# A change to a kernel

A Trainium2 kernel in Tile for eight cores. Each change is traced through the code before it is run; then its result is given, and at the end why.

## The inputs

From the reference program:

~~~python
D_MODEL = 1024
BATCH = 1
SEQ = 2048
DEPTH = 1
HEAD_DIM = 64
D_DIFF = D_MODEL // 2
D_DIL = D_MODEL - D_DIFF
DIFF_V_DIM = 2 * HEAD_DIM
N_HEADS_DIFF = D_DIFF // DIFF_V_DIM
N_HEADS_DIL = D_DIL // HEAD_DIM
D_MIX = D_DIFF + D_DIL
D_IN = 3 * D_DIFF + 3 * D_DIL
DIL_PATTERNS = ((128, 1), (512, 4), (2048, 16))
DIL_BLOCK = 64
Q_BLOCK = 128
D_FF = 4 * D_MODEL
D_PLE = 256
ROPE_THETA = 10000.0
NORM_EPS = 1e-6
SUBLN_EPS = 1e-5
NEG_INF = -1e30
kernel_name = "hybrid_diffattn_dilated_encoder_layer"
_drawn_inputs = setup_float32
def setup_float32(seed: int = 0) -> dict:
    key = jax.random.key(0)
    ks = jax.random.split(key, 20)
    f32 = jnp.float32
    nrm = lambda k, shape, s: jax.random.normal(k, shape, f32) * s
    gain = lambda k, shape: 1.0 + 0.05 * jax.random.normal(k, shape, f32)
    return {
        "x": jax.random.normal(ks[0], (BATCH, SEQ, D_MODEL), f32),
        "p": jax.random.normal(ks[1], (DEPTH, BATCH, SEQ, D_PLE), f32),
        "w_in": nrm(ks[2], (DEPTH, D_MODEL, D_IN), D_MODEL ** -0.5),
        "w_out": nrm(ks[3], (DEPTH, D_MIX, D_MODEL), D_MIX ** -0.5),
        "g_mix": gain(ks[4], (DEPTH, D_MODEL)),
        "lambda_q1": nrm(ks[5], (DEPTH, HEAD_DIM), 0.1),
        "lambda_k1": nrm(ks[6], (DEPTH, HEAD_DIM), 0.1),
        "lambda_q2": nrm(ks[7], (DEPTH, HEAD_DIM), 0.1),
        "lambda_k2": nrm(ks[8], (DEPTH, HEAD_DIM), 0.1),
        "g_subln": gain(ks[9], (DEPTH, DIFF_V_DIM)),
        "g_mlp": gain(ks[10], (DEPTH, D_MODEL)),
        "w_up": nrm(ks[11], (DEPTH, D_MODEL, D_FF), D_MODEL ** -0.5),
        "w_down": nrm(ks[12], (DEPTH, D_FF, D_MODEL), 0.5 * D_FF ** -0.5),
        "g_ple": gain(ks[13], (DEPTH, D_MODEL)),
        "w_ple_gate": nrm(ks[14], (DEPTH, D_MODEL, D_MODEL), D_MODEL ** -0.5),
        "w_ple_proj": nrm(ks[15], (DEPTH, D_PLE, D_MODEL), D_PLE ** -0.5),
        "g_final": gain(ks[16], (D_MODEL,)),
    }
def setup_float32(seed=0):
    import zlib
    import numpy as np
    out = dict(_drawn_inputs(seed))
    spreads = {}
    factors = {'lambda_q1': 8.0, 'lambda_k2': 3.149, 'g_ple': 7.338}
    for name, (base, spread) in spreads.items():
        noise = np.random.default_rng([zlib.crc32(name.encode()), seed]).standard_normal(out[name].shape)
        drawn = base * np.exp(spread * noise) if base else spread * noise
        out[name] = __import__('jax').numpy.asarray(drawn.astype(out[name].dtype))
    for name, factor in factors.items():
        out[name] = (out[name] * factor).astype(out[name].dtype)
    return out
def setup_inputs():
    return {k: jnp.asarray(v).astype(jnp.bfloat16) for k, v in setup_float32(0).items()}
~~~

## The kernel

This version passes the check below.

~~~python
import math
import numpy as np
import ml_dtypes
import concourse.bass as bass
import concourse.tile as tile
from concourse import mybir
BF = mybir.dt.bfloat16
F = mybir.dt.float32
ACT = mybir.ActivationFunctionType
ALU = mybir.AluOpType
AX = mybir.AxisListType
RG = [list(range(8))]
S = 2048
D = 1024
def input_shard_spec():
    return {
        "x": (None, ("core_a", "core_b", "hbm"), None),
        "p": (None, None, ("core_a", "core_b", "hbm"), None),
    }
def _tables():
    bf = ml_dtypes.bfloat16
    inv = 10000.0 ** (-np.arange(0, 64, 2, dtype=np.float32) / 64.0)
    ang = np.arange(S, dtype=np.float32)[None, :] * inv[:, None]
    cos, sin = np.cos(ang), np.sin(ang)
    cosT = np.concatenate([cos] * 4, axis=0)
    sinT = np.concatenate([-sin, sin, -sin, sin], axis=0)
    big = np.float32(3.3e38)
    pp = np.arange(128)[:, None]
    c = np.arange(256)[None, :]
    m = np.where((c >= pp) & (c <= pp + 128), big, 0.0)
    ma = np.concatenate([m[:, 128:256], m[:, 0:128], m, m, m], axis=1)
    m16 = np.where(np.abs(pp - np.arange(128)[None, :]) <= 64, big, 0.0)
    misc = np.concatenate([np.eye(128), m16, ma], axis=1)
    return (
        np.concatenate([cosT, sinT], axis=0).astype(np.float32).astype(bf),
        misc.astype(np.float32).astype(bf),
    )
def kernel(tc, ins, outs):
    nc = tc.nc
    trig_np, misc_np = _tables()
    trig = nc.inline_tensor(trig_np, name="trig")
    misc_d = nc.inline_tensor(misc_np, name="misc_tab")
    pid = nc.gpsimd.partition_id()
    KB = 1024
    from contextlib import ExitStack
    with ExitStack() as st:
        ov = st.enter_context(tc.sbuf_pool(name="ov", bufs=1))
        sb = st.enter_context(tc.sbuf_pool(name="sb", bufs=1))
        wk = st.enter_context(tc.sbuf_pool(name="wk", bufs=2))
        sm = st.enter_context(tc.sbuf_pool(name="sm", bufs=4))
        pb = st.enter_context(tc.psum_pool(name="pb", bufs=2))
        po = st.enter_context(tc.psum_pool(name="po", bufs=4))
        dr = st.enter_context(tc.tile_pool(name="dr", bufs=1, space=bass.MemoryType.DRAM))
        loads = []
        def wload(out, in_):
            i = nc.sync.dma_start(out=out, in_=in_)
            loads.append(i)
            if len(loads) > 2:
                tc.add_manual_dep(
                    i.ins, loads[-3].ins.name,
                    mybir.DependencyInfo(mybir.DependencyClass.Sync, mybir.DependencyReason.DATA),
                    reason="bounded prefetch",
                )
            return i
        xin = sb.tile([128, 2, D], BF, name="xin")
        for c in range(2):
            nc.sync.dma_start(out=xin[:, c, :], in_=ins["x"][0, 128 * c:128 * c + 128, :])
        misc = sb.tile([128, 1280], BF, name="misc")
        nc.scalar.dma_start(out=misc[:, 0:128], in_=misc_d[:, 0:128])
        ident, m16, ma = misc[:, 0:128], misc[:, 128:256], misc[:, 256:1280]
        growa = ov.tile([8, 128], BF, name="growa", offset=121 * KB)
        grow = ov.tile([32, 128], BF, name="grow", offset=122 * KB)
        nc.vector.memset(grow[:], 0.0)
        nc.scalar.dma_start(out=growa[:], in_=ins["g_mix"][0, :].rearrange("(k p) -> k p", p=128))
        cs = sb.tile([128, 2, 256], BF, name="cs")
        nc.gpsimd.dma_start(out=cs[:], in_=trig[:, bass.ds(pid * 256, 256)].rearrange("(a p) t -> p a t", a=2))
        win = {}
        order = [("kd", 512), ("qd", 0), ("kg", 2048), ("qg", 1536), ("vd", 1024), ("vg", 2560)]
        for i, (n, c0) in enumerate(order):
            t = ov.tile([128, 8, 512], BF, name=f"win_{n}", offset=8 * KB * i)
            win[n] = t
            wload(t[:], ins["w_in"][0, :, c0:c0 + 512].rearrange("(k p) n -> p k n", p=128))
        nc.sync.dma_start(out=grow[0:8, :], in_=ins["g_mlp"][0, :].rearrange("(k p) -> k p", p=128))
        nc.sync.dma_start(out=grow[8:16, :], in_=ins["g_ple"][0, :].rearrange("(k p) -> k p", p=128))
        nc.sync.dma_start(out=grow[16:17, :], in_=ins["g_subln"][0:1, :])
        nc.sync.dma_start(out=misc[:, 128:1280], in_=misc_d[:, 128:1280])
        lamv = ov.tile([128, 4, 64], BF, name="lamv", offset=117 * KB)
        for i, n in enumerate(["lambda_q1", "lambda_q2", "lambda_k1", "lambda_k2"]):
            nc.sync.dma_start(out=lamv[:, i, :], in_=ins[n][0, :].partition_broadcast(128))
        gfin = sb.tile([128, D], BF, name="gfin")
        nc.sync.dma_start(out=gfin[:], in_=ins["g_final"][:].partition_broadcast(128))
        prow = ov.tile([128, 2, 256], BF, name="prow", offset=116 * KB)
        nc.sync.dma_start(out=prow[:], in_=ins["p"][0, 0].rearrange("(c p) e -> p c e", c=2))
        RX, RO, R4 = 128 * KB, 136 * KB, 64 * KB
        w_gate = sb.tile([128, 8, D], BF, name="w_gate_s")
        w_ple = ov.tile([128, 2, D], BF, name="w_ple_s", offset=RX + 4 * KB)
        wload(w_ple[:], ins["w_ple_proj"][0].rearrange("(k p) n -> p k n", p=128))
        for hh in range(2):
            wload(w_gate[:, 4 * hh:4 * hh + 4, :], ins["w_ple_gate"][0, 512 * hh:512 * hh + 512, :].rearrange("(k p) n -> p k n", p=128))
        o = RO
        def at(shape, name, dt=BF, **kw):
            nonlocal o
            t = ov.tile(shape, dt, name=name, offset=o, **kw)
            n = 2 if dt == BF else 4
            for d in shape[1:]:
                n *= d
            o += (n + 31) // 32 * 32 * kw.get("bufs", 1)
            return t
        sK = at([64, 8, 2, 256], "sK")
        sQ = at([64, 8, 2, 2, 64], "sQ")
        sV = at([128, 8, 2, 130], "sV")
        o_end = o
        o = R4
        o_sDk = o
        sDk = at([64, 8, 256], "sDk")
        o_sDq = o
        sDq = at([64, 8, 256], "sDq")
        sVd = at([128, 8, 2, 64], "sVd")
        rVd = at([128, 16, 64], "rVd")
        Kd = at([65, 2560], "Kd")
        Qd = at([65, 2048], "Qd")
        V1 = at([128, 17, 128], "V1")
        V4 = at([128, 5, 4, 128], "V4")
        V16 = at([128, 16, 128], "V16")
        assert o <= 99 * KB, o
        o = 99 * KB
        rK = at([65, 8, 2, 256], "rK")
        rQ = at([65, 8, 2, 2, 64], "rQ")
        rV = at([128, 8, 2, 130], "rV")
        o_pt = max(o, 116 * KB)
        assert o_pt + 12 * KB <= RX, o
        nc.vector.memset(sV[:, :, :, 128:130], 1.0)
        nc.vector.memset(rK[64:65, :, :, :], 1.0)
        nc.vector.memset(rQ[64:65, :, :, :, :], 0.0)
        nc.vector.memset(Kd[64:65, :], 0.0)
        nc.vector.memset(Kd[64:65, 256:2304], 1.0)
        zt = ov.tile([128, 2, 64], BF, name="zt", offset=120 * KB)
        nc.vector.memset(zt[:], 0.0)
        vpad = dr.tile([2560, 64], BF, name="vpad")
        nc.sync.dma_start(out=vpad[0:256, :].rearrange("(t p) d -> p t d", p=128), in_=zt[:])
        nc.sync.dma_start(out=vpad[2304:2560, :].rearrange("(t p) d -> p t d", p=128), in_=zt[:])
        def late_consts():
            nc.gpsimd.memset(Kd[0:64, 0:256], 0.0)
            nc.gpsimd.memset(Kd[0:64, 2304:2560], 0.0)
            nc.gpsimd.memset(Qd[64:65, :], 0.0)
            nc.gpsimd.memset(V1[:, :, 64:128], 1.0)
            nc.gpsimd.memset(V1[0:64, 0, 64:128], 0.0)
            nc.gpsimd.memset(V1[64:128, 16, 64:128], 0.0)
            nc.gpsimd.memset(V4[:, :, :, 64:128], 1.0)
            nc.gpsimd.memset(V4[0:64, 0, :, 64:128], 0.0)
            nc.gpsimd.memset(V4[64:128, 4, :, 64:128], 0.0)
            nc.gpsimd.memset(V16[:, :, 64:128], 1.0)
        gcol = sb.tile([128, 32], F, name="gcol")
        gsub = sb.tile([128, 1], F, name="gsub")
        neglam = sb.tile([128, 1], F, name="neglam")
        def gains(src, lo, n):
            gps = po.tile([128, 32], BF, name="one")
            nc.tensor.transpose(gps[:, 0:n], src[0:n, :], ident[0:n, 0:n])
            nc.vector.tensor_copy(gcol[:, lo:lo + n], gps[:, 0:n])
        def late_gains():
            gains(grow, 8, 24)
            nc.vector.tensor_scalar(gsub[:], gcol[:, 24:25], 1.0 - (0.8 - 0.6), None, op0=ALU.mult)
            lamp = ov.tile([128, 2, 64], F, name="lamp", offset=118 * KB)
            nc.vector.tensor_tensor(lamp[:], lamv[:, 0:2, :], lamv[:, 2:4, :], op=ALU.mult)
            lams = sb.tile([128, 2], F, name="lams")
            nc.vector.tensor_reduce(lams[:], lamp[:], axis=AX.X, op=ALU.add)
            lame = sb.tile([128, 2], F, name="lame")
            nc.scalar.activation(lame[:], lams[:], ACT.Exp)
            lam_init = 0.8 - 0.6 * math.exp(0.0)
            nc.vector.scalar_tensor_tensor(neglam[:], lame[:, 1:2], -lam_init, lame[:, 0:1], op0=ALU.add, op1=ALU.subtract)
        gains(growa, 0, 8)
        mhalf = sb.tile([128, 4], F, name="mhalf")
        nc.vector.memset(mhalf[:], -0.5)
        def rsqrt(out, in_, eps, n):
            t = sm.tile([128, n], F, name=f"rs_in{n}")
            nc.gpsimd.tensor_scalar(t[:], in_, eps, None, op0=ALU.add)
            nc.gpsimd.tensor_tensor(out, t[:], mhalf[:, 0:n], op=ALU.pow)
        def rstd_of(in_ap, n, eps, width):
            junk = wk.tile([128, width], BF, name=f"junk{width}", bufs=1)
            ss = sm.tile([128, 1], F, name="ss")
            nc.scalar.activation(junk[:], in_ap, ACT.Square, scale=1.0 / math.sqrt(n), accum_out=ss[:])
            r = sm.tile([128, 1], F, name="rstd")
            rsqrt(r[:], ss[:], eps, 1)
            return r
        def norm_T(in_ap, gbase, out_ap):
            r = rstd_of(in_ap, D, 1e-6, D)
            hn = wk.tile([128, D], BF, name="hn", bufs=1)
            nc.vector.tensor_scalar(hn[:], in_ap, r[:], None, op0=ALU.mult)
            tp = po.tile([128, 8, 128], BF, name="one")
            for k in range(8):
                nc.tensor.transpose(tp[:, k, :], hn[:, 128 * k:128 * k + 128], ident)
            nc.vector.tensor_tensor(
                out_ap, tp[:], gcol[:, gbase:gbase + 8].unsqueeze(2).broadcast_to([128, 8, 128]), op=ALU.mult)
        xT = ov.tile([128, 8, 256], BF, name="xT", offset=RX)
        for c in range(2):
            norm_T(xin[:, c, :], 0, xT[:, :, 128 * c:128 * c + 128])
        ropen = [0]
        def rope_block(wt):
            ps = pb.tile([128, 4, 256], F, name="big")
            for b in range(4):
                for k in range(8):
                    nc.tensor.matmul(ps[:, b, :], wt[:, k, 128 * b:128 * b + 128], xT[:, k, :], start=(k == 0), stop=(k == 7))
            i = ropen[0] % 2
            ropen[0] += 1
            raw = ov.tile([128, 4, 256], BF, name=f"raw{ropen[0]}", offset=(48 + 8 * i) * KB)
            sw = ov.tile([128, 4, 256], BF, name=f"sw{ropen[0]}", offset=(50 + 8 * i) * KB)
            m1 = ov.tile([128, 4, 256], BF, name=f"m1{ropen[0]}", offset=(52 + 8 * i) * KB)
            m2 = ov.tile([128, 4, 256], BF, name=f"m2{ropen[0]}", offset=(54 + 8 * i) * KB)
            nc.scalar.copy(raw[:], ps[:])
            for g in range(4):
                nc.vector.tensor_copy(sw[32 * g:32 * g + 32, :, :], raw[32 * (g ^ 1):32 * (g ^ 1) + 32, :, :])
            nc.vector.tensor_tensor(m1[:], raw[:], cs[:, 0, :].unsqueeze(1).broadcast_to([128, 4, 256]), op=ALU.mult)
            nc.vector.tensor_tensor(m2[:], sw[:], cs[:, 1, :].unsqueeze(1).broadcast_to([128, 4, 256]), op=ALU.mult)
            return m1, m2
        def a2a(dst, src, pattern):
            with tc.collective(replica_groups=RG, shared_outs=[dst], sems=1) as cc:
                (recv,) = cc.sems
                inc = cc.remote_dma_broadcast_einops(dst, src, remote_sem=recv, rearrange=pattern)
                cc.wait_inc(recv, inc, acquire=[dst])
        PAT = "R p S f -> S p R f"
        dK = rK[0:64].rearrange("p s m r -> p s (m r)")
        dQ = rQ[0:64].rearrange("p s m c i -> p s (m c i)")
        dKg = Kd[0:64, 256:2304].rearrange("p (s r) -> p s r", s=8)
        dQg = Qd[0:64, :].rearrange("p (s r) -> p s r", s=8)
        dV = rV[:].rearrange("p s c d -> p s (c d)")
        dVg = rVd[:].rearrange("p (s c) d -> p s (c d)", s=8)
        def v_block(wt, evac):
            for c in range(2):
                ps = po.tile([128, 512], F, name="one")
                for k in range(8):
                    nc.tensor.matmul(ps[:], xT[:, k, 128 * c:128 * c + 128], wt[:, k, :], start=(k == 0), stop=(k == 7))
                evac(c, ps)
        with tc.collective(replica_groups=RG, shared_outs=[dK, dQ, dKg, dQg, dV, dVg], sems=6) as cc:
            incs = []
            def send(i, dst, src):
                incs.append(cc.remote_dma_broadcast_einops(dst, src, remote_sem=cc.sems[i], rearrange=PAT))
            def wait(i, dst):
                cc.wait_inc(cc.sems[i], incs[i], acquire=[dst])
            m1, m2 = rope_block(win["kd"])
            sK5 = sK[:].rearrange("p (h u) m r -> p h u m r", u=2)
            for m in range(2):
                q = slice(64 * m, 64 * m + 64)
                nc.vector.tensor_tensor(sK5[:, :, 0, m, :], m1[q], m2[q], op=ALU.add)
            nc.vector.tensor_copy(sK5[:, :, 1, :, :], sK5[:, :, 0, :, :])
            send(0, dK, sK[:].rearrange("p s m r -> p s (m r)"))
            late_consts()
            m1, m2 = rope_block(win["qd"])
            for m in range(2):
                q = slice(64 * m, 64 * m + 64)
                for c in range(2):
                    v1 = m1[q, :, 128 * c:128 * c + 128].rearrange("p h (u i) -> p h u i", u=2)
                    v2 = m2[q, :, 128 * c:128 * c + 128].rearrange("p h (u i) -> p h u i", u=2)
                    ov_ = sQ[:, :, m, c, :].rearrange("p (h u) i -> p h u i", u=2)
                    nc.vector.tensor_tensor(ov_, v1, v2, op=ALU.add)
            send(1, dQ, sQ[:].rearrange("p s m c i -> p s (m c i)"))
            for i, n, dst, rdst in ((2, "kg", sDk, dKg), (3, "qg", sDq, dQg)):
                m1, m2 = rope_block(win[n])
                d4 = dst[:].rearrange("p (b u) r -> p b u r", u=2)
                for u in range(2):
                    q = slice(64 * u, 64 * u + 64)
                    nc.vector.tensor_tensor(d4[:, :, u, :], m1[q], m2[q], op=ALU.add)
                send(i, rdst, dst[:])
            wait(0, dK)
            wait(1, dQ)
            v_block(win["vd"], lambda c, ps: nc.scalar.copy(
                sV[:, :, c, 0:128].rearrange("p (h u) d -> p h u d", u=2),
                ps[:].rearrange("p (h d) -> p h d", h=4).unsqueeze(2).broadcast_to([128, 4, 2, 128])))
            send(4, dV, sV[:].rearrange("p s c d -> p s (c d)"))
            v_block(win["vg"], lambda c, ps: nc.scalar.copy(sVd[:, :, c, :], ps[:].rearrange("p (h d) -> p h d", h=8)))
            send(5, dVg, sVd[:].rearrange("p s c d -> p s (c d)"))
            wait(4, dV)
            wait(2, dKg)
            wait(3, dQg)
            wait(5, dVg)
        nc.gpsimd.dma_start(out=vpad[256:2304, :].rearrange("(t p) d -> p t d", p=128), in_=rVd[:])
        nc.gpsimd.dma_start(out=V1[:, :, 0:64], in_=vpad[192:192 + 17 * 128, :].rearrange("(j p) d -> p j d", p=128))
        for r in range(4):
            nc.gpsimd.dma_start(out=V4[:, :, r, 0:64], in_=vpad[:, :].rearrange("(j p r) d -> p j r d", p=128, r=4)[:, :, r, :])
        nc.gpsimd.dma_start(out=V16[:, :, 0:64], in_=vpad[256:2304, :].rearrange("(p r) d -> p r d", r=16))
        late_gains()
        pT = sb.tile([128, 2, 256], BF, name="pT")
        tp = po.tile([128, 2, 256], BF, name="one")
        for c in range(2):
            for k in range(2):
                nc.tensor.transpose(tp[:, k, 128 * c:128 * c + 128], prow[:, c, 128 * k:128 * k + 128], ident)
        nc.scalar.copy(pT[:], tp[:])
        def ple_proj(c):
            ps = pb.tile([128, D], F, name="big")
            for n in range(2):
                for k in range(2):
                    nc.tensor.matmul(ps[:, 512 * n:512 * n + 512], pT[:, k, 128 * c:128 * c + 128], w_ple[:, k, 512 * n:512 * n + 512], start=(k == 0), stop=(k == 1))
            ple[c] = sb.tile([128, D], BF, name=f"ple{c}")
            nc.scalar.copy(ple[c][:], ps[:])
        ple = [None, None]
        ple_proj(0)
        ple_proj(1)
        w_out = ov.tile([128, 8, D], BF, name="w_out_s", offset=RO)
        for hh in range(2):
            wload(w_out[:, 4 * hh:4 * hh + 4, :], ins["w_out"][0, 512 * hh:512 * hh + 512, :].rearrange("(k p) n -> p k n", p=128))
        w_up = []
        for i in range(8):
            t = ov.tile([128, 8, 512], BF, name=f"w_up{i}", offset=8 * KB * i)
            w_up.append(t)
            wload(t[:], ins["w_up"][0, :, 512 * i:512 * i + 512].rearrange("(k p) n -> p k n", p=128))
        rO = []
        last_so = [None]
        def diff_attn(c, hook=None):
            accs = [po.tile([128, 3, 129], F, name="one") for _ in range(3)]
            for a in accs:
                nc.vector.memset(a[:], 0.0)
            def acc(i):
                return accs[i // 3][:, i % 3, :]
            for t in range(16):
                if hook is not None and t == 10:
                    hook()
                r, j = t // 2, t % 2
                sp = pb.tile([128, 2, 512], F, name="big")
                for m in range(2):
                    nc.tensor.matmul(
                        sp[:, m, :].rearrange("p (s i) -> p s i", s=8),
                        rK[:, r, m, 128 * j:128 * j + 128], rQ[:, :, m, c, :], start=True, stop=True)
                pt = ov.tile([128, 2, 512], BF, name="pt", offset=o_pt, bufs=4)
                nc.scalar.activation(pt[:], sp[:], ACT.Exp, scale=0.125)
                for qt in range(4):
                    for m in range(2):
                        nc.tensor.matmul(
                            acc(2 * qt + m), pt[:, m, 128 * qt:128 * qt + 128], rV[:, r, j, 0:129],
                            start=False, stop=(t == 15), skip_group_check=True)
            rl = sm.tile([128, 9], F, name="rl")
            for b in range(3):
                n = 3 if b < 2 else 2
                nc.vector.reciprocal(rl[:, 3 * b:3 * b + n].unsqueeze(2), accs[b][:, 0:n, 128:129])
            rl2 = sm.tile([128, 4], F, name="rl2")
            nc.vector.tensor_scalar(rl2[:], rl[:, 0:8].rearrange("p (q m) -> p q m", m=2)[:, :, 1], neglam[:], None, op0=ALU.mult)
            od = ov.tile([128, 4, 128], F, name="od", offset=o_pt + 8 * KB)
            ss = sm.tile([128, 4], F, name="ss4")
            for qt in range(4):
                t2 = wk.tile([128, 128], F, name="t2")
                nc.vector.tensor_scalar(t2[:], acc(2 * qt + 1)[:, 0:128], rl2[:, qt:qt + 1], None, op0=ALU.mult)
                nc.vector.scalar_tensor_tensor(od[:, qt, :], acc(2 * qt)[:, 0:128], rl[:, 2 * qt:2 * qt + 1], t2[:], op0=ALU.mult, op1=ALU.add)
                junk = wk.tile([128, 128], BF, name="junk128", bufs=1)
                nc.scalar.activation(junk[:], od[:, qt, :], ACT.Square, scale=1.0 / math.sqrt(128.0), accum_out=ss[:, qt:qt + 1])
            rs = sm.tile([128, 4], F, name="rs4")
            rsqrt(rs[:], ss[:], 1e-5, 4)
            on = ov.tile([128, 4, 128], BF, name="on", offset=o_pt + 10 * KB)
            nc.vector.tensor_tensor(on[:], od[:], rs[:].unsqueeze(2).broadcast_to([128, 4, 128]), op=ALU.mult)
            tp = po.tile([128, 512], BF, name="one")
            for qt in range(4):
                nc.tensor.transpose(tp[:, 128 * qt:128 * qt + 128], on[:, qt, :], ident)
            so = ov.tile([128, 8, 64], BF, name="so", offset=o_pt + 11 * KB)
            last_so[0] = nc.vector.tensor_scalar(so[:].rearrange("p s i -> p (s i)"), tp[:], gsub[:], None, op0=ALU.mult)
            ro = sb.tile([128, 8, 64], BF, name=f"ro{c}")
            a2a(ro[:], so[:], "R p S f -> S p R f")
            rO.append(ro)
        def dil_attn():
            acc = [po.tile([128, 512], F, name="one") for _ in range(4)]
            for a in acc:
                nc.vector.memset(a[:], 0.0)
            def kslice(c0, step):
                return Kd[:, c0:c0 + 127 * step + 1:step]
            def qslice(c0, step, n):
                return Qd[:, c0:c0 + (n - 1) * step + 1:step]
            tiles = []
            mids = [(128 * j, 1, 128 * (j - 1), 256, V1[:, j, :]) for j in range(1, 16)]
            e0 = (0, 1, 0, 128, V1[:, 0, :])
            e1 = (128 * 16, 1, 128 * 15, 128, V1[:, 16, :])
            off1 = 192
            g1 = [[e0, e1] + mids[0:3], mids[3:7], mids[7:11], mids[11:15]]
            for g in g1:
                tiles.append((1, [(k + off1, s, q, n, v) for (k, s, q, n, v) in g]))
            for rho in range(4):
                g = []
                for j in (0, 4, 1, 2, 3):
                    q0 = 0 if j == 0 else 128 * (j - 1)
                    n = 128 if j in (0, 4) else 256
                    g.append((rho + 512 * j, 4, rho + 4 * q0, n, V4[:, j, rho, :]))
                tiles.append((4, g))
            for h in range(2):
                tiles.append((16, [(256 + rho, 16, rho, 128, V16[:, rho, :]) for rho in range(8 * h, 8 * h + 8)]))
            last = len(tiles) - 1
            for ti, (dil, g) in enumerate(tiles):
                sp = pb.tile([128, 1024], F, name="big")
                col = 0
                cols = []
                for (k0, s, q0, n, v) in g:
                    nc.tensor.matmul(sp[:, col:col + n], kslice(k0, s), qslice(q0, s, n), start=True, stop=True)
                    cols.append(col)
                    col += n
                assert col == 1024
                pt_ = ov.tile([128, 2, 512], BF, name="pt", offset=o_pt, bufs=4)
                pt = pt_[:].rearrange("p a b -> p (a b)")
                nc.scalar.activation(pt, sp[:], ACT.Exp, scale=0.125)
                if dil == 16:
                    mask = m16.unsqueeze(1).broadcast_to([128, 8, 128])
                    pv = pt.rearrange("p (a b) -> p a b", a=8)
                elif len(g) == 5:
                    mask, pv = ma, pt
                else:
                    mask = ma[:, 256:512].unsqueeze(1).broadcast_to([128, 4, 256])
                    pv = pt.rearrange("p (a b) -> p a b", a=4)
                nc.vector.tensor_tensor(pv, pv, mask, op=ALU.min)
                for (k0, s, q0, n, v), c0 in zip(g, cols):
                    if dil == 16:
                        for b in range(4):
                            nc.tensor.matmul(acc[b][:, q0:q0 + 31 * 16 + 1:16], v, pt[:, c0 + 32 * b:c0 + 32 * b + 32],
                                             start=False, stop=(ti == last), skip_group_check=True)
                    elif dil == 4:
                        for a in range(n // 128):
                            b = (q0 + 4 * 128 * a) // 512
                            rho = q0 % 4
                            nc.tensor.matmul(acc[b][:, rho:rho + 127 * 4 + 1:4], v, pt[:, c0 + 128 * a:c0 + 128 * a + 128],
                                             start=False, stop=False, skip_group_check=True)
                    else:
                        if q0 // 512 == (q0 + n - 1) // 512:
                            pieces = [(0, n)]
                        else:
                            pieces = [(0, 128), (128, 128)]
                        for (a, w) in pieces:
                            b, x0 = (q0 + a) // 512, (q0 + a) % 512
                            nc.tensor.matmul(acc[b][:, x0:x0 + w], v, pt[:, c0 + a:c0 + a + w],
                                             start=False, stop=False, skip_group_check=True)
            sD = ov.tile([64, 8, 256], BF, name="sDo", offset=R4)
            dS = ov.tile([128, 4, 512], F, name="dS", offset=RX)
            for b in range(4):
                if b % 2:
                    nc.scalar.copy(dS[:, b, :], acc[b][:])
                else:
                    nc.vector.tensor_copy(dS[:, b, :], acc[b][:])
            for b in range(4):
                rl = ov.tile([64, 512], F, name="rlD", offset=o_pt + 8 * KB)
                nc.vector.reciprocal(rl[:], dS[64:128, b, :])
                nc.vector.tensor_tensor(sD[:, 2 * b:2 * b + 2, :].rearrange("p s r -> p (s r)"), dS[0:64, b, :], rl[:], op=ALU.mult)
            rD = ov.tile([64, 8, 256], BF, name="rDo", offset=R4 + 4 * KB)
            a2a(rD[:], sD[:], "R p S f -> S p R f")
            mixD = sb.tile([128, 4, 256], BF, name="mixD")
            r4 = rD[:].rearrange("p (j u) r -> p j u r", u=2)
            nc.vector.tensor_copy(mixD[0:64], r4[:, :, 0, :])
            nc.vector.tensor_copy(mixD[64:128], r4[:, :, 1, :])
            return mixD
        h = [None, None]
        hT = [None, None]
        uT = [None, None]
        def out_proj(c):
            ps = pb.tile([128, D], F, name="big")
            for n in range(2):
                for k in range(8):
                    lhsT = rO[c][:, 2 * k:2 * k + 2, :].rearrange("p s i -> p (s i)") if k < 4 else mixD[:, k - 4, 128 * c:128 * c + 128]
                    nc.tensor.matmul(ps[:, 512 * n:512 * n + 512], lhsT, w_out[:, k, 512 * n:512 * n + 512], start=(k == 0), stop=(k == 7))
            h[c] = sb.tile([128, D], F, name=f"h{c}")
            nc.vector.tensor_tensor(h[c][:], ps[:], xin[:, c, :], op=ALU.add)
            hT[c] = wk.tile([128, 8, 128], BF, name="hT")
            norm_T(h[c][:], 8, hT[c][:])
        def up(c):
            uT[c] = ov.tile([128, 32, 128], BF, name=f"uT{c}", offset=RX if c == 0 else RO)
            for f in range(8):
                ps = po.tile([128, 4, 128], F, name="one")
                for b in range(4):
                    for k in range(8):
                        nc.tensor.matmul(ps[:, b, :], w_up[f][:, k, 128 * b:128 * b + 128], hT[c][:, k, :], start=(k == 0), stop=(k == 7))
                rl = wk.tile([128, 4, 128], BF, name="relu")
                nc.scalar.activation(rl[:], ps[:], ACT.Relu)
                nc.vector.tensor_tensor(uT[c][:, 4 * f:4 * f + 4, :], rl[:], rl[:], op=ALU.mult)
        DN = list(range(8, 16)) + list(range(0, 8)) + list(range(16, 32))
        def down(c):
            ps = pb.tile([128, D], F, name="big")
            for n in range(2):
                for k in DN:
                    nc.tensor.matmul(ps[:, 512 * n:512 * n + 512], uT[c][:, k, :], w_dn[k // 4][:, k % 4, 512 * n:512 * n + 512], start=(k == DN[0]), stop=(k == DN[-1]))
                s_ = slice(512 * n, 512 * n + 512)
                nc.vector.tensor_tensor(h[c][:, s_], h[c][:, s_], ps[:, s_], op=ALU.add)
        def gate(c):
            hT2 = wk.tile([128, 8, 128], BF, name="hT")
            norm_T(h[c][:], 16, hT2[:])
            ps = pb.tile([128, D], F, name="big")
            for n in range(2):
                for k in range(8):
                    nc.tensor.matmul(ps[:, 512 * n:512 * n + 512], hT2[:, k, :], w_gate[:, k, 512 * n:512 * n + 512], start=(k == 0), stop=(k == 7))
            sg = ov.tile([128, D], BF, name=f"sg{c}", offset=RO + (12 + 2 * c) * KB)
            nc.scalar.activation(sg[:], ps[:], ACT.Sigmoid)
            nc.vector.tensor_tensor(sg[:], sg[:], ple[c][:], op=ALU.mult)
            nc.vector.tensor_tensor(h[c][:], h[c][:], sg[:], op=ALU.add)
            r = rstd_of(h[c][:], D, 1e-6, D)
            ob = ov.tile([128, D], BF, name=f"ob{c}", offset=RO + (8 + 2 * c) * KB)
            nc.vector.scalar_tensor_tensor(ob[:], h[c][:], r[:], gfin[:], op0=ALU.mult, op1=ALU.mult)
            ga = ov.tile([128, 8, D], BF, name=f"ga{c}", offset=16 * c * KB)
            with tc.collective(replica_groups=RG, shared_outs=[ga[:]], sems=1) as cc:
                (recv,) = cc.sems
                inc = cc.remote_dma_broadcast_einops(ga[:], ob[:], remote_sem=recv, repeat="R p f -> S p R f")
                cc.wait_inc(recv, inc, acquire=[ga[:]])
            nc.sync.dma_start(out=outs[0][0].rearrange("(r c p) d -> p r c d", r=8, c=2)[:, :, c, :], in_=ga[:])
        diff_attn(0)
        mixD = dil_attn()
        w_dn = [None] * 8
        def load_dn(i):
            t = ov.tile([128, 4, D], BF, name=f"w_dn{i}", offset=(64 + 8 * i) * KB)
            w_dn[i] = t
            return wload(t[:], ins["w_down"][0, 512 * i:512 * i + 512, :].rearrange("(k p) n -> p k n", p=128))
        for i in (2, 3, 1, 0):
            load_dn(i)
        diff_attn(1, hook=lambda: out_proj(0))
        for i in (4, 5, 6, 7):
            d = load_dn(i)
            tc.add_manual_dep(
                d.ins, last_so[0].ins.name,
                mybir.DependencyInfo(mybir.DependencyClass.Sync, mybir.DependencyReason.DATA), reason="exchange first")
        up(0)
        out_proj(1)
        down(0)
        up(1)
        down(1)
        gate(0)
        gate(1)
~~~

## The check

Each version is built for the chip and then run in the instruction-level simulator with its race detector on. The run must end, and the outputs must be finite and agree with the reference within bounds. A version can fail by a data race, a semaphore race, a deadlock, NaN or inf, wrong values, a read of memory that it has not written, or a refusal by the build. The simulator fills memory that was never written with NaN and refuses most reads of bytes that still belong to an earlier tile. Tile gives a tile its slot at its first write; tiles of one tag take their slots in the order in which the code first writes them, while other ready work may be reordered; a deadlock over slots is found when the kernel is built.

## Change 1, to the kernel above

~~~diff
--- before.py
+++ after.py
@@ -33,11 +33,13 @@
     misc = np.concatenate([np.eye(128), m16, ma], axis=1)
     return (
         np.concatenate([cosT, sinT], axis=0).astype(np.float32).astype(bf),
+        np.concatenate([np.zeros(256), np.ones(2048), np.zeros(256), np.ones(4096), np.zeros(2048)])[None, :].astype(np.float32).astype(bf),
         misc.astype(np.float32).astype(bf),
     )
 def kernel(tc, ins, outs):
     nc = tc.nc
-    trig_np, misc_np = _tables()
+    trig_np, rows_np, misc_np = _tables()
+    rows = nc.inline_tensor(rows_np, name="rows")
     trig = nc.inline_tensor(trig_np, name="trig")
     misc_d = nc.inline_tensor(misc_np, name="misc_tab")
     pid = nc.gpsimd.partition_id()
@@ -130,26 +132,30 @@
         o_pt = max(o, 116 * KB)
         assert o_pt + 12 * KB <= RX, o
         nc.vector.memset(sV[:, :, :, 128:130], 1.0)
-        nc.vector.memset(rK[64:65, :, :, :], 1.0)
-        nc.vector.memset(rQ[64:65, :, :, :, :], 0.0)
-        nc.vector.memset(Kd[64:65, :], 0.0)
-        nc.vector.memset(Kd[64:65, 256:2304], 1.0)
+        nc.sync.dma_start(out=Kd[64:65, :], in_=rows[:, 0:2560])
+        nc.sync.dma_start(out=rK[64:65].rearrange("p s m r -> p (s m r)"), in_=rows[:, 2560:6656])
+        nc.sync.dma_start(out=rQ[64:65].rearrange("p s m c i -> p (s m c i)"), in_=rows[:, 6656:8704])
+        nc.sync.dma_start(out=Qd[64:65, :], in_=rows[:, 6656:8704])
         zt = ov.tile([128, 2, 64], BF, name="zt", offset=120 * KB)
         nc.vector.memset(zt[:], 0.0)
         vpad = dr.tile([2560, 64], BF, name="vpad")
         nc.sync.dma_start(out=vpad[0:256, :].rearrange("(t p) d -> p t d", p=128), in_=zt[:])
         nc.sync.dma_start(out=vpad[2304:2560, :].rearrange("(t p) d -> p t d", p=128), in_=zt[:])
-        def late_consts():
-            nc.gpsimd.memset(Kd[0:64, 0:256], 0.0)
-            nc.gpsimd.memset(Kd[0:64, 2304:2560], 0.0)
-            nc.gpsimd.memset(Qd[64:65, :], 0.0)
-            nc.gpsimd.memset(V1[:, :, 64:128], 1.0)
-            nc.gpsimd.memset(V1[0:64, 0, 64:128], 0.0)
-            nc.gpsimd.memset(V1[64:128, 16, 64:128], 0.0)
-            nc.gpsimd.memset(V4[:, :, :, 64:128], 1.0)
-            nc.gpsimd.memset(V4[0:64, 0, :, 64:128], 0.0)
-            nc.gpsimd.memset(V4[64:128, 4, :, 64:128], 0.0)
-            nc.gpsimd.memset(V16[:, :, 64:128], 1.0)
+        def late_consts(after):
+            def ms(ap, v):
+                i = nc.gpsimd.memset(ap, v)
+                tc.add_manual_dep(
+                    i.ins, after.ins.name,
+                    mybir.DependencyInfo(mybir.DependencyClass.Sync, mybir.DependencyReason.DATA), reason="norm first")
+            ms(Kd[0:64, 0:256], 0.0)
+            ms(Kd[0:64, 2304:2560], 0.0)
+            ms(V1[:, :, 64:128], 1.0)
+            ms(V1[0:64, 0, 64:128], 0.0)
+            ms(V1[64:128, 16, 64:128], 0.0)
+            ms(V4[:, :, :, 64:128], 1.0)
+            ms(V4[0:64, 0, :, 64:128], 0.0)
+            ms(V4[64:128, 4, :, 64:128], 0.0)
+            ms(V16[:, :, 64:128], 1.0)
         gcol = sb.tile([128, 32], F, name="gcol")
         gsub = sb.tile([128, 1], F, name="gsub")
         neglam = sb.tile([128, 1], F, name="neglam")
@@ -195,6 +201,7 @@
         for c in range(2):
             norm_T(xin[:, c, :], 0, xT[:, :, 128 * c:128 * c + 128])
         ropen = [0]
+        raws = []
         def rope_block(wt):
             ps = pb.tile([128, 4, 256], F, name="big")
             for b in range(4):
@@ -206,7 +213,7 @@
             sw = ov.tile([128, 4, 256], BF, name=f"sw{ropen[0]}", offset=(50 + 8 * i) * KB)
             m1 = ov.tile([128, 4, 256], BF, name=f"m1{ropen[0]}", offset=(52 + 8 * i) * KB)
             m2 = ov.tile([128, 4, 256], BF, name=f"m2{ropen[0]}", offset=(54 + 8 * i) * KB)
-            nc.scalar.copy(raw[:], ps[:])
+            raws.append(nc.scalar.copy(raw[:], ps[:]))
             for g in range(4):
                 nc.vector.tensor_copy(sw[32 * g:32 * g + 32, :, :], raw[32 * (g ^ 1):32 * (g ^ 1) + 32, :, :])
             nc.vector.tensor_tensor(m1[:], raw[:], cs[:, 0, :].unsqueeze(1).broadcast_to([128, 4, 256]), op=ALU.mult)
@@ -243,7 +250,7 @@
                 nc.vector.tensor_tensor(sK5[:, :, 0, m, :], m1[q], m2[q], op=ALU.add)
             nc.vector.tensor_copy(sK5[:, :, 1, :, :], sK5[:, :, 0, :, :])
             send(0, dK, sK[:].rearrange("p s m r -> p s (m r)"))
-            late_consts()
+            late_consts(raws[0])
             m1, m2 = rope_block(win["qd"])
             for m in range(2):
                 q = slice(64 * m, 64 * m + 64)
@@ -311,8 +318,8 @@
             def acc(i):
                 return accs[i // 3][:, i % 3, :]
             for t in range(16):
-                if hook is not None and t == 10:
-                    hook()
+                if hook is not None:
+                    hook(t)
                 r, j = t // 2, t % 2
                 sp = pb.tile([128, 2, 512], F, name="big")
                 for m in range(2):
@@ -326,18 +333,23 @@
                         nc.tensor.matmul(
                             acc(2 * qt + m), pt[:, m, 128 * qt:128 * qt + 128], rV[:, r, j, 0:129],
                             start=False, stop=(t == 15), skip_group_check=True)
-            rl = sm.tile([128, 9], F, name="rl")
+            aS = ov.tile([128, 9, 129], F, name=f"aS{c}", offset=RX if c == 0 else 99 * KB)
             for b in range(3):
                 n = 3 if b < 2 else 2
-                nc.vector.reciprocal(rl[:, 3 * b:3 * b + n].unsqueeze(2), accs[b][:, 0:n, 128:129])
+                if b == 1:
+                    nc.vector.tensor_copy(aS[:, 3 * b:3 * b + n, :], accs[b][:, 0:n, :])
+                else:
+                    nc.scalar.copy(aS[:, 3 * b:3 * b + n, :], accs[b][:, 0:n, :])
+            rl = sm.tile([128, 9], F, name="rl")
+            nc.vector.reciprocal(rl[:, 0:8].unsqueeze(2), aS[:, 0:8, 128:129])
             rl2 = sm.tile([128, 4], F, name="rl2")
             nc.vector.tensor_scalar(rl2[:], rl[:, 0:8].rearrange("p (q m) -> p q m", m=2)[:, :, 1], neglam[:], None, op0=ALU.mult)
             od = ov.tile([128, 4, 128], F, name="od", offset=o_pt + 8 * KB)
             ss = sm.tile([128, 4], F, name="ss4")
             for qt in range(4):
                 t2 = wk.tile([128, 128], F, name="t2")
-                nc.vector.tensor_scalar(t2[:], acc(2 * qt + 1)[:, 0:128], rl2[:, qt:qt + 1], None, op0=ALU.mult)
-                nc.vector.scalar_tensor_tensor(od[:, qt, :], acc(2 * qt)[:, 0:128], rl[:, 2 * qt:2 * qt + 1], t2[:], op0=ALU.mult, op1=ALU.add)
+                nc.vector.tensor_scalar(t2[:], aS[:, 2 * qt + 1, 0:128], rl2[:, qt:qt + 1], None, op0=ALU.mult)
+                nc.vector.scalar_tensor_tensor(od[:, qt, :], aS[:, 2 * qt, 0:128], rl[:, 2 * qt:2 * qt + 1], t2[:], op0=ALU.mult, op1=ALU.add)
                 junk = wk.tile([128, 128], BF, name="junk128", bufs=1)
                 nc.scalar.activation(junk[:], od[:, qt, :], ACT.Square, scale=1.0 / math.sqrt(128.0), accum_out=ss[:, qt:qt + 1])
             rs = sm.tile([128, 4], F, name="rs4")
@@ -420,34 +432,40 @@
                             nc.tensor.matmul(acc[b][:, x0:x0 + w], v, pt[:, c0 + a:c0 + a + w],
                                              start=False, stop=False, skip_group_check=True)
             sD = ov.tile([64, 8, 256], BF, name="sDo", offset=R4)
-            dS = ov.tile([128, 4, 512], F, name="dS", offset=RX)
+            dN = ov.tile([128, 2, 512], F, name="dN", offset=RX)
+            dL = ov.tile([128, 2, 512], F, name="dL", offset=RX + 4 * KB)
             for b in range(4):
-                if b % 2:
-                    nc.scalar.copy(dS[:, b, :], acc[b][:])
-                else:
-                    nc.vector.tensor_copy(dS[:, b, :], acc[b][:])
-            for b in range(4):
-                rl = ov.tile([64, 512], F, name="rlD", offset=o_pt + 8 * KB)
-                nc.vector.reciprocal(rl[:], dS[64:128, b, :])
-                nc.vector.tensor_tensor(sD[:, 2 * b:2 * b + 2, :].rearrange("p s r -> p (s r)"), dS[0:64, b, :], rl[:], op=ALU.mult)
-            rD = ov.tile([64, 8, 256], BF, name="rDo", offset=R4 + 4 * KB)
-            a2a(rD[:], sD[:], "R p S f -> S p R f")
+                q = slice(64 * (b // 2), 64 * (b // 2) + 64)
+                nc.scalar.copy(dN[q, b % 2, :], acc[b][0:64, :])
+                nc.vector.tensor_copy(dL[q, b % 2, :], acc[b][64:128, :])
             mixD = sb.tile([128, 4, 256], BF, name="mixD")
-            r4 = rD[:].rearrange("p (j u) r -> p j u r", u=2)
-            nc.vector.tensor_copy(mixD[0:64], r4[:, :, 0, :])
-            nc.vector.tensor_copy(mixD[64:128], r4[:, :, 1, :])
-            return mixD
+            def finish():
+                for j in range(2):
+                    rl = ov.tile([128, 512], F, name="rlD", offset=o_pt + 8 * KB)
+                    nc.vector.reciprocal(rl[:], dL[:, j, :])
+                    for u in range(2):
+                        q = slice(64 * u, 64 * u + 64)
+                        b = 2 * u + j
+                        nc.vector.tensor_tensor(sD[:, 2 * b:2 * b + 2, :].rearrange("p s r -> p (s r)"), dN[q, j, :], rl[q], op=ALU.mult)
+                rD = ov.tile([64, 8, 256], BF, name="rDo", offset=R4 + 4 * KB)
+                a2a(rD[:], sD[:], "R p S f -> S p R f")
+                r4 = rD[:].rearrange("p (j u) r -> p j u r", u=2)
+                nc.vector.tensor_copy(mixD[0:64], r4[:, :, 0, :])
+                nc.vector.tensor_copy(mixD[64:128], r4[:, :, 1, :])
+            return mixD, finish
         h = [None, None]
         hT = [None, None]
         uT = [None, None]
-        def out_proj(c):
-            ps = pb.tile([128, D], F, name="big")
-            for n in range(2):
-                for k in range(8):
-                    lhsT = rO[c][:, 2 * k:2 * k + 2, :].rearrange("p s i -> p (s i)") if k < 4 else mixD[:, k - 4, 128 * c:128 * c + 128]
-                    nc.tensor.matmul(ps[:, 512 * n:512 * n + 512], lhsT, w_out[:, k, 512 * n:512 * n + 512], start=(k == 0), stop=(k == 7))
-            h[c] = sb.tile([128, D], F, name=f"h{c}")
-            nc.vector.tensor_tensor(h[c][:], ps[:], xin[:, c, :], op=ALU.add)
+        def out_half(c, n):
+            if n == 0:
+                h[c] = sb.tile([128, D], F, name=f"h{c}")
+            ps = po.tile([128, 512], F, name="one")
+            for k in range(8):
+                lhsT = rO[c][:, 2 * k:2 * k + 2, :].rearrange("p s i -> p (s i)") if k < 4 else mixD[:, k - 4, 128 * c:128 * c + 128]
+                nc.tensor.matmul(ps[:], lhsT, w_out[:, k, 512 * n:512 * n + 512], start=(k == 0), stop=(k == 7))
+            s_ = slice(512 * n, 512 * n + 512)
+            nc.vector.tensor_tensor(h[c][:, s_], ps[:], xin[:, c, s_], op=ALU.add)
+        def out_norm(c):
             hT[c] = wk.tile([128, 8, 128], BF, name="hT")
             norm_T(h[c][:], 8, hT[c][:])
         def up(c):
@@ -468,17 +486,25 @@
                     nc.tensor.matmul(ps[:, 512 * n:512 * n + 512], uT[c][:, k, :], w_dn[k // 4][:, k % 4, 512 * n:512 * n + 512], start=(k == DN[0]), stop=(k == DN[-1]))
                 s_ = slice(512 * n, 512 * n + 512)
                 nc.vector.tensor_tensor(h[c][:, s_], h[c][:, s_], ps[:, s_], op=ALU.add)
-        def gate(c):
-            hT2 = wk.tile([128, 8, 128], BF, name="hT")
-            norm_T(h[c][:], 16, hT2[:])
+        hT2 = [None, None]
+        gps_ = [None, None]
+        def gate_pre(c):
+            hT2[c] = wk.tile([128, 8, 128], BF, name="hT")
+            norm_T(h[c][:], 16, hT2[c][:])
+        def gate_mm(c):
             ps = pb.tile([128, D], F, name="big")
+            gps_[c] = ps
             for n in range(2):
                 for k in range(8):
-                    nc.tensor.matmul(ps[:, 512 * n:512 * n + 512], hT2[:, k, :], w_gate[:, k, 512 * n:512 * n + 512], start=(k == 0), stop=(k == 7))
+                    nc.tensor.matmul(ps[:, 512 * n:512 * n + 512], hT2[c][:, k, :], w_gate[:, k, 512 * n:512 * n + 512], start=(k == 0), stop=(k == 7))
+        def gate_post(c):
+            ps = gps_[c]
             sg = ov.tile([128, D], BF, name=f"sg{c}", offset=RO + (12 + 2 * c) * KB)
-            nc.scalar.activation(sg[:], ps[:], ACT.Sigmoid)
-            nc.vector.tensor_tensor(sg[:], sg[:], ple[c][:], op=ALU.mult)
-            nc.vector.tensor_tensor(h[c][:], h[c][:], sg[:], op=ALU.add)
+            for n in range(2):
+                s_ = slice(512 * n, 512 * n + 512)
+                nc.scalar.activation(sg[:, s_], ps[:, s_], ACT.Sigmoid)
+                nc.vector.tensor_tensor(sg[:, s_], sg[:, s_], ple[c][:, s_], op=ALU.mult)
+                nc.vector.tensor_tensor(h[c][:, s_], h[c][:, s_], sg[:, s_], op=ALU.add)
             r = rstd_of(h[c][:], D, 1e-6, D)
             ob = ov.tile([128, D], BF, name=f"ob{c}", offset=RO + (8 + 2 * c) * KB)
             nc.vector.scalar_tensor_tensor(ob[:], h[c][:], r[:], gfin[:], op0=ALU.mult, op1=ALU.mult)
@@ -489,7 +515,7 @@
                 cc.wait_inc(recv, inc, acquire=[ga[:]])
             nc.sync.dma_start(out=outs[0][0].rearrange("(r c p) d -> p r c d", r=8, c=2)[:, :, c, :], in_=ga[:])
         diff_attn(0)
-        mixD = dil_attn()
+        mixD, dil_finish = dil_attn()
         w_dn = [None] * 8
         def load_dn(i):
             t = ov.tile([128, 4, D], BF, name=f"w_dn{i}", offset=(64 + 8 * i) * KB)
@@ -497,16 +523,30 @@
             return wload(t[:], ins["w_down"][0, 512 * i:512 * i + 512, :].rearrange("(k p) n -> p k n", p=128))
         for i in (2, 3, 1, 0):
             load_dn(i)
-        diff_attn(1, hook=lambda: out_proj(0))
+        def hook(t):
+            if t == 1:
+                dil_finish()
+            if t == 9:
+                out_half(0, 0)
+            if t == 11:
+                out_half(0, 1)
+                out_norm(0)
+        diff_attn(1, hook=hook)
         for i in (4, 5, 6, 7):
             d = load_dn(i)
             tc.add_manual_dep(
                 d.ins, last_so[0].ins.name,
                 mybir.DependencyInfo(mybir.DependencyClass.Sync, mybir.DependencyReason.DATA), reason="exchange first")
         up(0)
-        out_proj(1)
+        out_half(1, 0)
+        out_half(1, 1)
+        out_norm(1)
         down(0)
         up(1)
+        gate_pre(0)
         down(1)
-        gate(0)
-        gate(1)
+        gate_pre(1)
+        gate_mm(0)
+        gate_mm(1)
+        gate_post(0)
+        gate_post(1)
~~~

### Trace

1. Hunks in order.
 - `_tables`/`rows`: an 8704-column constant row.
 - Row 64 of Kd, rK, rQ and Qd: four memsets on VectorE and one on GpSimd become four sync DMAs.
 - `late_consts(after)`: GpSimd memsets gain a Sync edge to `raws[0]`.
 - `rope_block`: records its ACT copy.
 - `diff_attn`: the hook runs at every `t`; accumulators go to `aS`, at RX for c=0 and at 99 KB for c=1.
 - `dil_attn`: `dS` becomes `dN`/`dL`, and division plus exchange move into `finish()`.
 - `out_proj`: becomes `out_half`/`out_norm`, on tag "one" instead of "big".
 - `gate`: split into pre, mm and post.
 - Tail: `dil_finish()` runs at t=1 of `diff_attn(1)`, after `for i in (2, 3, 1, 0): load_dn(i)`.

2. Rows. 256+2048+256 = 2560 columns fill `Kd[64:65, :]` with 0/1/0. Columns 2560:6656 are 4096 ones, and rK's row holds 8·2·256 = 4096. Columns 6656:8704 are 2048 zeros; rQ's row is 8·2·2·64 = 2048 and Qd's is 2048. All values match the removed memsets. The exchanges write partitions 0:64 only, so row 64 is disjoint from them, and the QK matmuls read the row after the tracked DMA.

3. `late_consts`. Does the new edge make a cycle? `raws[0]` is the first rope block's ACT copy; it needs xT and win_kd, and nothing from the memsets. The removed `Qd[64:65, :]` memset is replaced by a DMA. The edge is satisfied early.

4. PSUM slots in `diff_attn(1)`. Tag "one" has four slots. Three are held by `accs`, and `out_half(0, 0)` at t=9 takes the fourth. Its DVE add frees it, then `out_half(0, 1)` at t=11 takes it, then `tp` in `norm_T`. Each tile is 2 KiB at most, one bank. There is never a fifth live tile, so these slots suffice.

5. `aS`. Size is 9·129·4 = 4644 bytes. Index 8 is never written (n=2 for b=2), but the reads are `aS[:, 0:8, 128:129]` and `2 * qt + 1` up to 7. For c=0 it lies at 128 KB to about 132.5 KB, over xT and the head of w_ple, both consumed earlier. For c=1 it lies at 99 to 103.5 KB inside rK, whose last read is the t=15 QK matmul, before the accumulators close. `w_dn4` at 96 to 104 KB carries an edge to `last_so[0]`, which follows every read of that `aS`. That order is forced.

6. `dN`/`dL`. For b=0..3, q is the lower half for 0,1 and the upper for 2,3, column b%2. In `finish`, `b = 2 * u + j` reads `dN[q, j, :]` with u=b//2, so the mapping agrees. Both SBUF inputs of the multiply start in the same quadrant. ACT reads partitions 0:64 of a bank and DVE reads 64:128; the Trainium skill's PSUM page says different quadrants of one bank do not collide. rlD is 2 KB at 124 to 126 KB; od of `diff_attn(1)` comes later. Values hold.

7. Addresses of sDo and rDo. R4 = 64 KB: sDo takes 64 to 68 KB and rDo 68 to 72 KB. `w_dn{i}` is at `(64 + 8 * i) * KB`, so w_dn0 covers 64 to 72 KB, exactly both. Formerly sDo and rDo were written inside `dil_attn()`, before `load_dn(0)`. Now the code writes w_dn0 first, and sDo's first write sits in `finish()` at t=1 of `diff_attn(1)`. The early call `sD = ov.tile(...)` reserves nothing; the slot comes at the first write.

8. If w_dn0 takes 64 to 72 KB first, what does sDo wait for? It waits for w_dn0's release. The last reader is `down(1)`, and already `down(0)` reads `w_dn[k // 4]` for k=0..3. `down(0)` needs uT0, from hT[0], from `out_norm(0)`, from `out_half(0, n)`, which reads `mixD` for k≥4. mixD is copied from rDo, filled by the exchange of sDo. The circle is closed: sDo → mixD → h[0] → uT0 → down → release of w_dn0 → sDo.

9. Can sDo still come first? The tags differ, so ready work may be reordered. w_dn0 has `loads[-3]` = w_dn3 as its prefetch edge. w_dn3 covers 88 to 96 KB, over V1 (85 to 89.25), V4 (to 94.25) and V16 (to 98.25), so it waits for the last dilated AV matmul. The previous owners of 64 to 72 KB, sDk and sDq, were sent long before. So w_dn0 becomes ready one 1 MiB load after the last AV matmul, a few microseconds.

10. sDo's first write needs, after that same matmul, the DVE copies of four banks (512 columns each, about 0.65 µs apiece), possibly the memsets of `diff_attn(1)`, and a 512-column reciprocal. That is also a few microseconds. No line forces sDo ahead of w_dn0; program order favours w_dn0, and the SP queue has nothing else to do. The two times are close, so escape is possible but not guaranteed.

11. Gate split. hT has two slots: `gate_pre(0)` reuses hT[0]'s after up(0), and `gate_pre(1)` hT[1]'s after up(1), which precedes it. "big" has two slots, for mm(0) and mm(1), with down(1)'s released by its adds. sg and ob lie over w_out at RO+8 to RO+16 KB, consumed by `out_half(1, 1)`. These places hold.

12. Weighing. Arithmetic, PSUM slots, aS and the gate order hold. The one fault is the inversion of w_dn0 and sDo/rDo over 64 to 72 KB: if slots are granted in written order it is a slot cycle that the build finds. Only a scheduler that issues sDo's multiply before w_dn0's load escapes. The forecast is a deadlock at build, with real room for a pass because the load is held back by w_dn3.

Verdict before the run: it deadlocks (chance of passing: 39 in 100).

### Result

The version deadlocked.

~~~text
concourse.bass_interp.DeadlockException: Deadlock detected!
Tile rlD_1060 (needed by I-1061, InstReciprocal from kernel.py::445) is waiting for a slot of tag 'offset=126976 bytes=2048 bufs=1 align_bytes=32' of pool 'ov' (bufs=1); all of that tag's slots are held by rlD_1056.
Tile rDo_1064 (needed by I-1065, InstRemoteDMABroadcastHostgenTriggerAnt from kernel.py::223) is waiting for a slot of tag 'offset=69632 bytes=4096 bufs=1 align_bytes=32' of pool 'ov' (bufs=1); live tiles on the bytes of that tag's free slots: w_dn0_1035.
Tile sDo_1017 (needed by I-1058, InstTensorTensor from kernel.py::449) is waiting for a slot of tag 'offset=65536 bytes=4096 bufs=1 align_bytes=32' of pool 'ov' (bufs=1); live tiles on the bytes of that tag's free slots: w_dn0_1035.
Tile t2_1327 (needed by I-1328, InstTensorScalarPtr from kernel.py::351) is waiting for a slot of tag 't2' (without tag= or offset=, a tile's tag is its name) of pool 'wk' (bufs=2); all of that tag's slots are held by t2_1317, t2_1322.
If the tiles on a line above must be live at the same time, raise bufs= for their tag or give some of them another tag.
If tiles on the same bytes must be live at the same time, give one of them other bytes, for example with offset= or a larger ring window.
Core 0, ins I-1062, InstTensorTensor from kernel.py::449 deadlocked waiting for instruction I-1061, InstReciprocal from kernel.py::445 to complete in instruction I-1062
Core 0, ins I-1063, InstTensorTensor from kernel.py::449 deadlocked waiting for instruction I-1061, InstReciprocal from kernel.py::445 to complete in instruction I-1063
Core 0, ins I-1067, InstRemoteDMABroadcastHostgenTriggerAnt from kernel.py::225 deadlocked waiting for instruction I-1059, InstTensorTensor from kernel.py::449 to complete in instruction I-1067
Core 0, ins I-1067, InstRemoteDMABroadcastHostgenTriggerAnt from kernel.py::225 deadlocked waiting for instruction I-1063, InstTensorTensor from kernel.py::449 to complete in instruction I-1067
[cut]
~~~

## Trying a fix

Steps 7 and 8 found it: w_dn0_1035 holds the bytes that sDo_1017 (offset 65536) and rDo_1064 (offset 69632) wait for. rlD_1060 stalls behind rlD_1056, whose multiplies need sDo. Only `load_dn(0)` overlaps them, so it must follow `dil_finish()`.

~~~diff
--- before.py
+++ after.py
@@ -522,9 +522,10 @@
             w_dn[i] = t
             return wload(t[:], ins["w_down"][0, 512 * i:512 * i + 512, :].rearrange("(k p) n -> p k n", p=128))
-        for i in (2, 3, 1, 0):
+        for i in (2, 3, 1):
             load_dn(i)
         def hook(t):
             if t == 1:
                 dil_finish()
+                load_dn(0)
             if t == 9:
                 out_half(0, 0)
~~~

sDo and rDo now come first in the code on 64 to 72 KB, and w_dn0 waits for the send and the mixD copies, neither of which needs it. The load order stays 2, 3, 1, 0, so every prefetch edge keeps its partner, and `down(0)` still comes later. No space or PSUM slot is added. The remaining risk is a fault in the aS, dN or gate code that the deadlock hid; their ranges and slots recount cleanly. Chance of passing: 88 in 100.

The patched version passed the check.

The pass confirms that with w_dn0 written after `dil_finish()` the wait no longer closes, and that no hidden fault shows; the patched version was not run on a chip. The patch cures the fault for the check. The deferred division and exchange stay, and w_dn0 again waits for the exchange and the mixD copies, as it did before the change. "sDo and rDo now come first in the code on 64 to 72 KB" is true only against w_dn0: sDk and sDq use those bytes earlier.

## Why change 1 failed

The deciding rule is how Tile treats tiles placed by offset that overlap: it keeps their first writes in program order, and each waits for the last use of the tiles written earlier on its bytes. The early `ov.tile` call for sDo reserves nothing, as the text of the check says.

The kernel before the change was protected because `dil_attn()` wrote and consumed both tiles before any `load_dn`.

On a chip. The build stops while the instructions are being ordered, so no program exists and nothing reaches a chip.

The trace in hindsight. The forecast was right and reached the true cause. Step 7 decided it with the byte ranges, and step 8 closed the circle through mixD.

Steps 9, 10 and 12 erred in leaving room for a pass. "The tags differ, so ready work may be reordered" does not apply to overlapping tiles placed by offset: their first writes keep program order, so sDo could not win the bytes whatever the timing. The 39 in 100 rested on an escape that did not exist. The same rule puts w_dn0 after sDo and rDo in the patched version.

Step 10 also overcounts. The first multiply reads `dN[q, 0, :]` and the reciprocal of `dL[:, 0, :]`, so by data it needs the DVE copies of banks 0 and 2 and the ACT copy of bank 0; the other two DVE copies precede it only in code order.

The trace did not foresee the rlD and t2 lines. The first is a consequence, and the second is likely one, since `od` shares rlD's offset. The pass bears out the trace's finding that the rows, PSUM slots, aS, dN/dL and the gate split raise no fault of their own in the check.

To carry over. When tile writes are deferred into a later function or hook, list every tile on the same bytes whose first write now comes earlier in the code, and check whether that tile's release depends on the deferred one. For overlapping tiles placed by offset, take program order as binding and weigh no timing.
